# A change to a kernel

A Trainium2 kernel in raw Bass. Each change is traced through the code before it is run; then its result is given, and at the end why.

## The inputs

From the reference program:

~~~python
D_MODEL = 1024
BATCH = 1
SEQ = 512
DEPTH = 1
CTX_LEN = 256
GRID_W = 64
N_MIXERS = 2
EPS = 1e-6
N_MOD = 6
HG_EXPAND = 128
HG_HEADS = D_MODEL // HG_EXPAND
HG_DV = D_MODEL // HG_HEADS
HG_CHUNK = 64
N_HG_PROJ = 5
POOL_WINDOWS = (2, 4, 8, 16)
POOL_GROUPS = len(POOL_WINDOWS)
POOL_GDIM = D_MODEL // POOL_GROUPS
N_EXPERTS = 16
N_EXPERT_GROUPS = 4
EXPERTS_PER_GROUP = N_EXPERTS // N_EXPERT_GROUPS
TOP_K = 2
D_EXPERT = 256
DEPTH_2 = 2
CHUNK = 64
N_CONV_LAYERS = (DEPTH_2 + 1) // 2
N_GDN_LAYERS = DEPTH_2 // 2
CONV_WIDTH = 3
GDN_HEADS = 8
GDN_HEAD_DIM = D_MODEL // GDN_HEADS
GDN_QK_DIM = GDN_HEADS * GDN_HEAD_DIM
GDN_V_DIM = GDN_HEADS * GDN_HEAD_DIM
GDN_CONV_WIDTH = 4
GDN_IN_DIM = 2 * GDN_QK_DIM + 2 * GDN_V_DIM + 2 * GDN_HEADS
N_GROUPS = 8
EXPERTS_PER_GROUP_2 = 8
N_EXPERTS_2 = N_GROUPS * EXPERTS_PER_GROUP_2
D_EXPERT_2 = D_MODEL // 4
D_SHARED = D_MODEL // 2
MOE_BLOCK = 128
NORM_EPS = 1e-6
_drawn_inputs = setup_inputs
def setup_inputs(seed=0):
    out = dict(first_inputs(seed))
    for name, value in second_inputs(seed + 1).items():
        if name != "x":
            out[name + "_2"] = value
    return out
def setup_inputs(seed=0):
    import zlib
    import numpy as np
    out = dict(_drawn_inputs(seed))
    spreads = {}
    factors = {'ctx': 27.267,
     'c_ctx': 6.793,
     'hg_lb_bwd': 2.975,
     'gdn_norm_w_2': 14.11,
     'moe_group_b_2': 5.052,
     'moe_expert_b_2': 5.57,
     'hg_lb_fwd': 4.157}
    for name, (base, spread) in spreads.items():
        noise = np.random.default_rng([zlib.crc32(name.encode()), seed]).standard_normal(out[name].shape)
        drawn = base * np.exp(spread * noise) if base else spread * noise
        out[name] = __import__('jax').numpy.asarray(drawn.astype(out[name].dtype))
    for name, factor in factors.items():
        out[name] = (out[name] * factor).astype(out[name].dtype)
    return out
~~~

## The kernel

This version passes the check below. Parts that the changes do not touch are left out, as marked.

~~~python
F = 1024
NTOK = 512
NCTX = 256
EPS = 1e-6
class Dry:
    def __getattr__(self, name):
        return lambda *a, **k: self
    def __enter__(self):
        return self
    def __exit__(self, *a):
        return False
    def __gt__(self, other):
        return self
class Line:
# ... lines 15 to 18 left out
    def mark(self, *label):
        self.n += 1
        if label:
            self.marks[label] = (self.sem, self.n)
        return self.sem, 1
# ... lines 24 to 27 left out
    def wait_ge(self, *marks):
        for m in marks:
            if m is not None and m[1] > self.passed.get(m[0], 0):
                self.e.wait_ge(m[0], m[1])
                self.passed[m[0]] = m[1]
    def skip(self, before):
        if before:
            self.e.wait_ge(self.sem, before)
        if self.n > before:
            self.e.sem_inc(self.sem, self.n - before)
class Arrive:
    def __init__(self, sem, marks):
        self.sem, self.marks, self.n = sem, marks, 0
    def next(self, *label):
        self.n += 1
        if label:
            self.marks[label] = (self.sem, 16 * self.n)
        return self.sem, 16
    def skip(self, e, before):
        if before:
            e.wait_ge(self.sem, 16 * before)
        if self.n > before:
            e.sem_inc(self.sem, 16 * (self.n - before))
class Turn:
    def __init__(self, which, held):
        self.which, self.held, self.n = list(which), held, 0
    def take(self, done):
        i = self.which[self.n % len(self.which)]
        self.n += 1
        before, self.held[i] = self.held.get(i), done
        return i, before
def program(nc, I, out):
# ... lines 60 to 78 left out
    for at_, n in ((2048, 2 * 2048), (6 * 2048 + 1024, 1024), (AR0 + 30976, 1024), (2 * 2048, 2 * 2048), (4 * 2048, 4 * 2048), (AR0 + 23040, 2048), (AR0 + 29184, 512), *((AR0 + o, 4096) for o in (6144, 8192, 12288, 16384, 18432, 20480, 27136)),
                   *((AR0 + o, 6144) for o in (0, 17408, 23552))):
        with nc.sbuf_tensor(f"before{at_}", [128, at_], f32):
            with nc.sbuf_tensor(f"second{at_}", [128, n], f32r) as second[at_]:
                pass
    ring = sb("ring", [128, RINGN * 2048])
    ar = sb("arena", [128, 32256])
# ... lines 86 to 121 left out
    state = {}
    P, V, A, G = (Line(n, sem(n + "_done"), marks) for n in ("pe", "ve", "ac", "gp"))
    S = Line("sp", None, marks)
# ... lines 125 to 130 left out
    d_over = [[sem(f"d_over{j}_{i}") for i in range(n)] for j, n in enumerate((7, 8, 8))]
    def at(*label):
        m = marks.get(label)
        if m is None and not state["dry"]:
            raise KeyError(label)
        return m
# ... lines 137 to 144 left out
    def D(name):
        return state["d"][name]
# ... lines 147 to 150 left out
    def meet(line, name):
        line.wait_ge(*(at("end", name, o) for o in ("pe", "ve", "ac", "gp") if o != line.name), line.here())
    def bank(*label):
        return PS[:, bank_of.get(label, 0), :]
    def take(turn, *label, done=None):
        bank_of[label], before = turn.take(done or ("ev", *label))
        if before:
            P.wait_ge(at(*before))
        return PS[:, bank_of[label], :]
    def mm(o, l, r, st, sp):
        return P.e.matmul(o, l, r, start=st, stop=sp)
# ... lines 162 to 165 left out
    def tr(o, i):
        return P.e.transpose(o, i, ident[:, :])
# ... lines 168 to 175 left out
    def ts(o, a, s1, s2, op0, op1, *label):
        V.wait_ge(V.here())
        if s2 is None:
            V.e.tensor_scalar(o, a, s1, None, op0).then_inc(*V.mark(*label))
        else:
            V.e.tensor_scalar(o, a, s1, s2, op0, op1).then_inc(*V.mark(*label))
# ... lines 182 to 211 left out
    def load(turn, src, k, done, *label, n=2048):
        slot_of[label], before = turn.take(done)
        if before:
            S.wait_ge(at(*before))
        S.e.dma_start(unit(*label, k=k, n=n), src).then_inc(*state["ring"][slot_of[label]].next("ld", *label))
# ... lines 217 to 223 left out
    def high(done, *label):
        pair_of[label], before = state["pairs"]["turn"].take(done)
        A.wait_ge(at("ld", *label), at(*before) if before else None)
# ... lines 227 to 235 left out
    stage = view(16384, 4, 128)
# ... lines 237 to 252 left out
    for name, src in (("gnorm", I["hg_gnorm"][0]), ("rb", I["router_b"]),
                      ("gb0", I["moe_group_b_2"][0]), ("eb0", I["moe_expert_b_2"][0]),
                      ("gb1", I["moe_group_b_2"][1]), ("eb1", I["moe_expert_b_2"][1]),
                      ("alog", I["gdn_a_log_2"][0]), ("dt", I["gdn_dt_bias_2"][0])):
# ... lines 257 to 262 left out
    m1 = mod1[:, :].rearrange("p (f v) -> p f v", v=2)
    m2 = [mod2[:, 48 * i:48 * i + 48] for i in range(2)]
    rs = small[:, 64:80]
# ... lines 266 to 317 left out
    MODS = [(I["w_mod"][0], 0, 2, colA[:, BM:BM + 48], m1)]
# ... lines 319 to 323 left out
        which = MODS[n // 24][1]
# ... lines 325 to 342 left out
    def mod_ve(g):
        _, _, nv, bias, dest = MODS[g // 6]
# ... lines 345 to 351 left out
    def first_sp():
        S.e.dma_start(xc, I["ctx"][0].rearrange("(t p) d -> p t d", p=128)).then_inc(*D("xc").next("ld", "xc"))
        S.e.dma_start(xl, I["x"][0].rearrange("(t p) d -> p t d", p=128)).then_inc(*D("xl").next("ld", "xl"))
        S.wait_ge(at("stage0"))
        for j, r, src in STAGED:
            S.e.dma_start(stage[r:r + src.shape[0], j, :], src).then_inc(*D("stage").next("ld", "stage"))
        turn = slots(*range(8))
        for n in range(8):
            mod_sp(n, turn)
        for o, src in ROWS:
            S.e.dma_start(o, src.partition_broadcast(128)).then_inc(*D("rows").next("ld", "rows"))
    def first_pe():
        turn = state["all"] = banks(0, 1, 2, 4, 5, 6, 7)
        b = take(turn, "cols")
        P.wait_ge(at("ident"), at("ld", "stage"))
# ... lines 367 to 374 left out
        P.wait_ge(at("xn"))
# ... lines 376 to 382 left out
    def first_ve():
        V.e.memset(stage, 0.0).then_inc(*V.mark("stage0"))
# ... lines 385 to 390 left out
        V.wait_ge(at("rs"))
# ... lines 392 to 426 left out
        turn = slots(0, 1)
        turn.n = 1
# ... lines 429 to 436 left out
        turn = state["all"]
# ... lines 438 to 453 left out
        for d, c0 in enumerate((LF, LB)):
# ... lines 455 to 501 left out
    def value_gp():
# ... lines 503 to 506 left out
        for ne, c_, p in ((16, 128, 128),):
            o = y_ds[ne][ne * c_:, :]
            G.e.dma_start(o.rearrange("(t p) d -> p t d", p=p), bc(zrow[0:p].unsqueeze(1), o.shape[0] // p, F)).then_inc(*D("zero").next("zero"))
# ... lines 510 to 535 left out
    def half_sp(key, h, done):
        c0 = {"q": 0, 0: 2 * F, 1: 3 * F}[key] + 128 * h
        S.wait_ge(at(*done))
        S.e.dma_start(hraw[key], w_in[:, c0:c0 + 128].rearrange("(k p) n -> p k n", p=128)).then_inc(*D(f"z{key}" if key != "q" else "zq").next("ld", "h", key, h))
# ... lines 540 to 549 left out
        turn = slots(0, 4)
# ... lines 551 to 588 left out
    def scores_pe(it):
        d, i_ = it % 2, it % 2
        turn = state["body"]
# ... lines 592 to 596 left out
        bs = take(turn, "sc", it)
# ... lines 598 to 631 left out
        for _ in proj_pe(0):
# ... lines 633 to 635 left out
        for _ in proj_pe(1):
# ... lines 637 to 732 left out
        for _ in elem_ac(0):
# ... lines 734 to 816 left out
    def states_ve(it):
# ... lines 818 to 821 left out
        before = None
        for s0 in (0, 4):
# ... lines 824 to 826 left out
            for x_, t in enumerate(some):
# ... lines 828 to 833 left out
                else:
                    stt(dst, before, dec[i][:, t:t + 1], kv, ALU.mult, ALU.add, *label)
                before = dst
# ... lines 837 to 845 left out
    def hgrn_ve():
        splits_ve(0)
        splits_ve(1)
        for _ in elem_ve(0):
# ... lines 850 to 874 left out
        ab(ABS1[:, 32:48], colA[:, N2:N2 + 8], m1[:, :, 0], 3)
    def elem_gp(it):
        G.wait_ge(at("y", it), at("ev", "zl", it), G.here())
        gtt(T[3], T[0], T[2], ALU.subtract, "t3", it)
    def hgrn_gp():
        G.wait_ge(at("ps", "modt", 2), at("h2", 7), at("hg2lo", 7), at("hg2hi", 7), at("hclo", 3))
        for o in scT:
            fill(o, 0.0, "zz")
        for it in range(16):
            elem_gp(it)
    def transposed2_pe(src, name, turn, *before):
        P.wait_ge(*before)
        for k in range(8):
            b = take(turn, name, k)
            for t in range(4):
                i = tr(b[:, t * 128:(t + 1) * 128], src[:, t, k * 128:(k + 1) * 128])
            i.then_inc(*P.mark("ps", name, k))
    def transposed2_ve(dst, name, ab_=None, full=None):
        for k in range(9):
            if k < 8 and ab_ is not None and k % 2 == 0:
                V.wait_ge(at("ps", name, k))
                ts(full[:, k, :], bank(name, k), ab_[:, k:k + 1], ab_[:, 8 + k:9 + k], ALU.mult, ALU.add, "ev", name, k)
            if k:
                j = k - 1
                V.wait_ge(at("hi", name, j))
                tt(dst[1][:, j, :], full[:, j, :] if full is not None else bank(name, j), dst[0][:, j, :].bitcast(f32), ALU.subtract,
                   "lo" if full is not None else "ev", name, j)
    def transposed2_ac(dst, name, ab_=None, full=None):
        for k in range(9):
            if k < 8 and ab_ is not None and k % 2:
                A.wait_ge(at("ps", name, k))
                act(full[:, k, :], bank(name, k), ACT.Identity, "ev", name, k, scale=ab_[:, k:k + 1], bias=ab_[:, 8 + k:9 + k])
            if k:
                j = k - 1
                A.wait_ge(at("ps", name, j), at("ev", name, j) if full is not None else None)
                act(dst[0][:, j, :], full[:, j, :] if full is not None else bank(name, j), ACT.Copy, "hi", name, j)
    def row_gp(col, diag, name, *before):
        G.wait_ge(*before)
# ... lines 913 to 962 left out
    def gate_sp():
        turn = slots(0, 1)
# ... lines 965 to 967 left out
        S.wait_ge(at("ps", "g", 3, 1))
        S.e.dma_start(x, I["x"][0].rearrange("(t p) d -> p t d", p=128)).then_inc(*D("x").next("ld", "x"))
        turn = slots(2, 3, 0)
# ... lines 971 to 974 left out
    def turn_gated_pe(u, turn):
        P.wait_ge(at("gated", u))
        for k in (2 * u, 2 * u + 1):
            b = take(turn, "oT", k)
            for t in range(4):
                i = tr(b[:, t * 128:(t + 1) * 128], og[:, t, k * 128:(k + 1) * 128])
            i.then_inc(*P.mark("ps", "oT", k))
    def gate_pe():
        turn = state["all"]
# ... lines 984 to 1060 left out
    def gate_gp():
        G.end("hgrn")
        meet(G, "hgrn")
        row_gp(m1[:, 16:24, 0], view(10240, F), "g1row", at("gts"))
        G.wait_ge(G.here())
        for i, a in enumerate((ABS1[:, 32:48], abn[0][1], abn[1][1])):
            G.e.dma_start(ab_d[i].rearrange("s (k p) -> p s k", p=128), a.rearrange("p (s k) -> p s k", k=8),
                          allow_slow_non_contiguous=True).then_inc(*D("ab_d").next("ab_d"))
        G.wait_ge(at("ab_d"))
        for i, a in enumerate(abm):
            G.e.dma_start(a.rearrange("p (s k) -> p s k", k=8), ab_d[i].rearrange("s (p k) -> p s k", p=128),
                          allow_slow_non_contiguous=True).then_inc(*D("abp").next("ld", "abp"))
    XN, H2T = view(4096, 4, F), view(8192, 8, 512)
# ... lines 1074 to 1087 left out
    def square(src, c, *label):
        act(DIAG, src, ACT.Square, accum_out=rs[:, c:c + 1])
        rsqrt(rs[:, c:c + 1], F, *label)
    def norm_x(name, t):
        A.wait_ge(at("sq2", name, t))
        act(XN[:, t, :], x[:, t, :], ACT.Copy, "xn", name, t, scale=rs[:, 4 + t:5 + t])
# ... lines 1094 to 1099 stand in the diff
        tt(x[:, t, :], x[:, t, :], XN[:, t, :], ALU.add, "x", name, t)
    def tiles_ve(first, second):
        for i in range(5):
            if i < 4:
                first(i)
            if i:
                second(i - 1)
    def tiles_ac(name, first, after):
        for i in range(6):
            if i < 4:
# ... lines 1110 to 1116 stand in the diff
        square(x[:, t, :], 4 + t, "sq2", name, t)
    def norm1_ac():
        for t in range(4):
            A.wait_ge(at("x1", t))
            square(x[:, t, :], 4 + t, "sq2", "h", t)
# ... lines 1122 to 1140 left out
    def rows_ve(name, u):
        for p in range(2):
            V.wait_ge(at("ps", name, u, p))
            tt(XN[:, 2 * p:2 * p + 2, 256 * u:256 * u + 256], two(bank(name, u, p)), bc(GROW[:, 256 * u:256 * u + 256].unsqueeze(1), 2, 256), ALU.mult, "rows", name, u, p)
# ... lines 1145 to 1150 left out
    def add_rows_ve(proj, name, m):
        for t in range(4):
            V.wait_ge(at("ps", proj, "t", t))
            tt(XN[:, t, 512:1024], bank(proj, "t", t), GROW[:, 512:1024], ALU.mult, "rows", proj, "t", t)
# ... lines 1155 to 1159 left out
            red(rs[:, t:t + 1], ssq[:, t, 0:3], ALU.add, "ssq", name, t)
            V.wait_ge(at("sq", name, t))
            stt(x[:, t, :], XN[:, t, :], rs[:, t:t + 1], x[:, t, :], ALU.mult, ALU.add, "x", name, t)
# ... lines 1163 to 1166 left out
    def add_rows_ac(proj, name, m):
        for t in range(4):
# ... lines 1169 to 1173 left out
            rsqrt(rs[:, t:t + 1], F, "sq", name, t)
# ... lines 1175 to 1177 left out
    class Moe:
        def __init__(self, i, before, NE, ab_, weights, shared, gate_col, router):
            self.i, self.before, self.NE, self.ab, self.weights, self.shared = i, before, NE, ab_, weights, shared
            self.gate_col, self.router = gate_col, router
            self.G_, self.C, self.NTH, self.NOV = (1, 128, 3, 7) if i == 0 else (4, 32, 15, 32)
# ... lines 1183 to 1188 stand in the diff
            self.place = RT0
            self.wr = wrt[:, 0:8 * self.NR].rearrange("p (k n) -> p k n", n=self.NR)
            self.hs2 = [slice(self.W * h, self.W * h + self.W) for h in range(self.G_)]
            tmp, NB, NOV = self.tmp, self.NB, self.NOV
            self.R = self.G_ * self.C
            ng, eg = (4, 4) if i == 0 else (8, 8)
            self.eg = eg
            self.el, self.elm = tmp(4, NE), tmp(4, NE)
            self.oh = tmp(8, NE)
            self.M = tmp(5 * NE // 2).bitcast(bf16).rearrange("p (t n) -> p t n", n=NE)
            self.es, self.o1, self.c1 = (tmp(4, eg) for _ in range(3))
# ... lines 1200 to 1205 left out
            self.nov, self.ove, self.ovs, self.cn = (tmp(NE) for _ in range(4))
            self.pp, self.ee, self.oo, self.bb, self.ff, self.hh, self.rr, self.uu = (tmp(4, 2) for _ in range(8))
            if i == 0:
                self.yi = tmp(4, 2).bitcast(i32)
            else:
                self.tokf, self.ws = tmp(NB, 4), tmp(NB)
            self.tz, self.idx = tmp(NB), tmp(NB).bitcast(i32)
            self.ei, self.eii, self.nvi = tmp(NOV), tmp(NOV).bitcast(i32), tmp(1).bitcast(i32)
# ... lines 1214 to 1217 left out
            self.after = ("ps", {"h": "wo", "c": "co", "g": "go"}[before], 3, 1)
# ... lines 1219 to 1226 left out
    MO = [Moe(0, "h", 16, abm[0], (I["moe_w_gate"][0], I["moe_w_up"][0], I["moe_w_down"][0]), None, m1[:, 40:48, 0], [I["router_w"]])]
# ... lines 1228 to 1231 left out
    def maybe(line, cond, body, *arrivals):
        n0, passed, a0 = line.n, dict(line.passed), [a.n for a in arrivals]
        with line.e.If(cond):
            body()
        with line.e.Else():
            line.skip(n0)
            for a, b in zip(arrivals, a0):
                a.skip(line.e, b)
        line.passed = passed
    def count_of(m, line):
        line.wait_ge(at("ei", m.i))
        return line.e.value_load(m.nvi[0:1, 0:1], min_val=0, max_val=m.NOV)
    def overflow(m, line, count, body, *arrivals):
        def rest(j):
# ... lines 1246 to 1252 stand in the diff
        c = 0
        for src in m.router:
            n = src.shape[1]
# ... lines 1256 to 1264 stand in the diff
        ring_ = [state["ring"][i] for i in range(8)]
        for w in range(3):
            for h in range(m.G_):
                j = m.G_ * (n - m.NS) + h
                wt, k = m.weights[w], (8, 8, 2)[w]
                def fetch():
                    src = None
                    if not state["dry"]:
                        e = S.e.value_load(m.eii[0:1, j:j + 1], min_val=0, max_val=m.NE - 1)
                        src = wt[bass.ds(e, 1)].rearrange("a (p k) n -> p (a k) n", p=128)
                    load(turn, src, k, done_with(m, n, w), "m", m.i, n, w, h)
                if h:
# ... lines 1277 to 1284 stand in the diff
        load(slots(15 + h), src, 4, ("ps", "sh", m.i, p, w, h), "sh", m.i, p, w, h, n=1024)
    def shared_down_sp(m, j):
        load(slots((11, 8)[j]), m.shared[2][256 * j:256 * j + 256, :].rearrange("(k p) n -> p k n", p=128), 2, ("ps", "sd", m.i, 3, 1), "sd", m.i, j)
    def expert_sp(m, turn, n, w, h):
        load(turn, m.weights[w][m.G_ * n + h].rearrange("(p k) n -> p k n", p=128), 8, done_with(m, n, w), "m", m.i, n, w, h)
    def begin_sp(m, turn):
        free = ("ps", "cv", 11, 1) if m.i == 1 else ("ps", "rc", 7, 1)
        state["slots"].update({12: free, 13: free, 14: ("sq2", m.before, 3), 15: m.after, 16: m.after, 9: None, 10: None})
# ... lines 1293 to 1296 left out
        for q in range(2):
            piece_sp(m, q)
        for n, w, h in ((0, 1, 2), (0, 1, 3), (1, 0, 0), (1, 0, 1)):
            expert_sp(m, turn, n, w, h)
        S.wait_ge(at("xn_d", m.i), at("ps", "h2T", m.i, 3, 1))
# ... lines 1302 to 1304 left out
        for q in range(2, 4):
            piece_sp(m, q)
        for h in range(1, 4):
            expert_sp(m, turn, 1, 1, h)
    def moe_sp(m, turn):
        if m.shared:
            begin_sp(m, turn)
# ... lines 1312 to 1334 stand in the diff
        else:
            S.wait_ge(at("comb", m.i, 7))
    def turn_pe(m, n):
        turn = state["units"]
        ba, bb = take(turn, "ta", m.i, n), take(turn, "tb", m.i, n)
        P.wait_ge(at("xg", m.i, n))
# ... lines 1341 to 1347 stand in the diff
        for w, b in enumerate(b2):
            P.wait_ge(*(at("ld", "m", m.i, n, w, h) for h in range(m.G_)))
            us = [unit("m", m.i, n, w, h) for h in range(m.G_)]
            for k in range(8):
# ... lines 1352 to 1357 stand in the diff
        for f in range(2):
            i = tr(b[:, f * 128:(f + 1) * 128], AA[n % 2][:, f * 128:(f + 1) * 128])
        i.then_inc(*P.mark("ps", "hid", m.i, n))
    def down_pe(m, n):
        turn = state["units"]
        b2 = take(turn, "down", m.i, n, 0), take(turn, "down", m.i, n, 1)
        P.wait_ge(at("ev", "hid", m.i, n), *(at("ld", "m", m.i, n, 2, h) for h in range(m.G_)))
        us = [unit("m", m.i, n, 2, h, k=2) for h in range(m.G_)]
        for f, b in enumerate(b2):
            for k in range(2):
                for h in range(m.G_):
                    i = mm(b[m.hs2[h], :], AT[n % 2][:, k, m.hs2[h]], us[h][:, k, f * 512:(f + 1) * 512], k == 0, k == 1)
        i.then_inc(*P.mark("ps", "down", m.i, n))
    def combine_pe(m, n):
        P.wait_ge(at("W", m.i, n), at("ev", "down", m.i, n, 1))
        for t in range(4):
            for f in range(2):
                b = take(state["units"], "cm", m.i, n, t, f)
                for j in range(2):
                    i = mm(b, WT[:, 128 * t:128 * t + 128], YP[j][:, 512 * f:512 * f + 512], j == 0, j == 1)
                i.then_inc(*P.mark("ps", "cm", m.i, n, t, f))
    def shared_pe(m):
        turn = state["side"]
# ... lines 1381 to 1428 left out
    def positions_pe(m):
        b = take(state["units"], "pos", m.i)
        o = b[:, 0:5 * m.NE].rearrange("p (t n) -> p t n", n=m.NE)
# ... lines 1432 to 1438 left out
    def tokens_pe(m, name, n0, n1):
        b = take(state["units"], name, m.i, done=({"tok": "idx", "tok2": "idx2"}[name] if m.i == 0 else {"tok": "tokf", "tok2": "tokf2"}[name], m.i))
        o = b[0:m.R, 0:n1 - n0]
        op3, _, obp, obt = one_hots(m, n1 - n0)
# ... lines 1443 to 1454 left out
    def moe_pe(m):
        some, state["units"], state["side"] = banks(*range(7)), *((banks(*range(5), 7), banks(5, 6)) if m.shared else (banks(*range(6)), banks(6, 7)))
        take(banks(7), "L", m.i)
        for t in range(4):
            b2 = take(some, "h2T", m.i, t, 0), take(some, "h2T", m.i, t, 1)
            P.wait_ge(at("xn", m.before, t))
            for k in range(8):
                i = tr(b2[k // 4][:, (k % 4) * 128:(k % 4) * 128 + 128], XN[:, t, k * 128:(k + 1) * 128])
# ... lines 1463 to 1467 left out
        more = shared_pe(m) if m.shared else iter(())
        next(more, None)
        positions_pe(m)
        next(more, None)
        tokens_pe(m, "tok", 0, m.NS)
# ... lines 1473 to 1494 stand in the diff
                    shares_pe(m, "share2", m.NV)
            if n == m.row_at:
                row_pe(DIAG, ("row", m.i), state["side"])
# ... lines 1498 to 1509 stand in the diff
            hidden_pe(m, n)
            down_pe(m, n)
            if m.shared:
                combine_pe(m, n)
        overflow(m, P, count, one)
    def turn_ve(m, n):
        i, b = n % 2, bank("ta", m.i, n)
        V.wait_ge(at("ps", "turn", m.i, n), at("ps", "gu", m.i, n - 2, 1) if n > 1 else None)
        for k in range(4):
            ts(XGT[i][:, k, :], b[:, k * 128:(k + 1) * 128], m.ab[:, k:k + 1], m.ab[:, 8 + k:9 + k], ALU.mult, ALU.add, "ev", "ta", m.i, n)
# ... lines 1520 to 1523 left out
    def hidden_ve(m, n):
        V.wait_ge(at("ps", "hid", m.i, n), at("ps", "down", m.i, n - 2) if n > 1 else None)
        cp(AT[n % 2], bank("hid", m.i, n)[:, 0:256].rearrange("p (f s) -> p f s", s=128), "ev", "hid", m.i, n)
    def down_ve(m, n):
        if m.shared:
            for f in range(2):
                V.wait_ge(at("ps", "down", m.i, n), at("hi", "y", m.i, n, f))
                stt(YP[1][:, 512 * f:512 * f + 512], bank("down", m.i, n, f), m.ws[:, n:n + 1], YP[0][:, 512 * f:512 * f + 512].bitcast(f32),
                    ALU.mult, ALU.subtract, "ev", "down", m.i, n, f)
            return
        V.wait_ge(at("ps", "down", m.i, n), at("y", m.i, n - 2) if n > 1 else None)
        cp(YB[n % 2][:, 0:512], bank("down", m.i, n, 0), "ev", "down", m.i, n, 0)
# ... lines 1536 to 1538 left out
    def combine_ve(m, n):
        for t in range(4):
            for f in range(2):
                o, b = XN[:, t, 512 * f:512 * f + 512], bank("cm", m.i, n, t, f)
                V.wait_ge(at("ps", "cm", m.i, n, t, f))
                if n:
                    tt(o, b, o, ALU.add, "ev", "cm", m.i, n, t, f)
                else:
                    cp(o, b, "ev", "cm", m.i, n, t, f)
    def shared_ve(m):
# ... lines 1549 to 1556 left out
        for t in range(4):
            for n in range(2):
                o = XN[:, t, n * 512:(n + 1) * 512]
# ... lines 1560 to 1562 left out
    def steps(n):
        for _ in range(n):
            yield
    BIG = 1024.0
    def first_max(a, n, g, oh, mx, cand, mn=None, label=()):
# ... lines 1568 to 1570 left out
        mn = RTY[:, 0:g] if mn is None else mn
# ... lines 1572 to 1579 left out
    def unit_of(m):
        if m.G_ == 1:
# ... lines 1582 to 1586 left out
        V.e.tensor_single_scalar(hi, hi, m.G_ - 1, ALU.bitwise_and).then_inc(*V.mark())
        cp(m.ff, hi)
        tt(m.uu, m.ee, m.ff, ALU.subtract)
        ts(m.uu, m.uu, 1.0 / m.G_, None, ALU.mult, None)
        ts(m.ff, m.ff, float(m.C), None, ALU.mult, None)
    def unit_hots(m, n0, n1, *label):
        n = n1 - n0
        _, oba, obp, obt = one_hots(m, n)
# ... lines 1595 to 1622 left out
    def route_ve(m):
        NE, eg = m.NE, m.eg
# ... lines 1625 to 1646 left out
        V.e.tensor_tensor(four(m.elm), four(m.el), bc(m.ohg.unsqueeze(3), 4, NE // eg, eg), ALU.mult).then_inc(*V.mark())
# ... lines 1648 to 1671 left out
        index_ve(m, "tok", 0, m.NS, "idx")
    def gates_of_ve(m, step):
# ... lines 1674 to 1685 left out
        else:
# ... lines 1687 to 1690 left out
            ts(m.sgate, m.sgate, 1.0, None, ALU.add, None)
            recip(m.sgate, m.sgate)
            ts(v1, v2, 1.0, None, ALU.add, None)
# ... lines 1694 to 1696 left out
    def more_places_ve(m, step):
        NE, NTH, NOV = m.NE, m.NTH, m.NOV
        if step == 0:
            b = bank("pos", m.i)
            cp(m.cn, b[:, 4 * NE:5 * NE], "ev", "pos", m.i)
            V.wait_ge(at("ps", "tok", m.i))
            big = RTX[:, 1024:1024 + NE * NTH].rearrange("p (e n) -> p e n", n=NTH)
            tt(big, bc(m.cn.unsqueeze(2), NE, NTH), bc(m.th.unsqueeze(1), NE, NTH), ALU.is_gt)
            red(m.nov, big, ALU.add)
            V.wait_ge(V.here())
            V.e.tensor_tensor_scan(m.ove, ones[:, 0:NE], m.nov, 0.0, ALU.mult, ALU.add).then_inc(*V.mark())
            tt(m.ovs, m.ove, m.nov, ALU.subtract)
            cand = RTX[:, 1024:1024 + 8 * NE].rearrange("p (t e) -> p t e", e=NE)
            tt(cand, m.oh, bc(m.ovs.unsqueeze(1), 8, NE), ALU.mult)
            red(f8(m.oo), cand, ALU.add)
        elif step == 1:
# ... lines 1713 to 1717 left out
            ts(ff, bb, 1.0, None, ALU.min, None)
            stt(oo, bb, float(NE - 1), oo, ALU.add, ALU.add)
# ... lines 1720 to 1725 left out
            unit_hots(m, m.NS, m.NB)
            cp(m.rr, pp)
            row_hots(m, "ohtok2", m.i)
            if m.shared:
                shares_ve(m, "share2", m.NV)
        elif step == 2:
            big = RTX[:, 0:NOV * NE].rearrange("p (j e) -> p j e", e=NE)
            V.wait_ge(at("ps", "tok2", m.i))
            if m.shared:
                share_ve(m, "share2", m.NS, m.NB)
            tt(big, bc(m.ove.unsqueeze(1), NOV, NE), bc(iota[:, 0:NOV].unsqueeze(2), NOV, NE), ALU.is_le)
            red(m.ei, big, ALU.add)
            ts(m.eii, m.ei, float(NE - 1), None, ALU.min, None)
            cp(m.nvi, m.ove[:, NE - 1:NE], "ei", m.i)
            index_ve(m, "tok2", m.NS, m.NB, "idx2")
            if m.shared:
                columns_ve(m, m.NS, m.NB)
# ... lines 1743 to 1745 left out
    def moe_ve(m):
# ... lines 1747 to 1749 left out
        more = shared_ve(m) if m.shared else iter(())
        turn_ve(m, 0)
        gates_of_ve(m, 1)
        if m.shared:
            shares_ve(m, "share", m.NS)
            columns_ve(m, 0, m.NS)
# ... lines 1756 to 1787 stand in the diff
            turn_ve(m, n)
            gate_up_ve(m, n)
            hidden_ve(m, n)
            down_ve(m, n)
            if m.shared:
                combine_ve(m, n)
        overflow(m, V, count, one)
        def mix(t):
            if m.shared:
# ... lines 1797 to 1799 left out
            stt(XN[:, t, :], m.ybuf[2 * t + 1], m.w12[:, t, 1:2], XN[:, t, :], ALU.mult, ALU.add, "mix", m.i, t)
            tt(XN[:, t, :], XN[:, t, :], GROW, ALU.mult)
            tt(x[:, t, :], x[:, t, :], XN[:, t, :], ALU.add, "mix", m.i, t)
        def final(t):
# ... lines 1804 to 1810 stand in the diff
        for k in range(4, 8):
            act(XGT[i][:, k, :], b[:, (k - 4) * 128:(k - 3) * 128], ACT.Identity, "ev", "tb", m.i, n, scale=m.ab[:, k:k + 1], bias=m.ab[:, 8 + k:9 + k])
    def gate_up_ac(m, n):
        A.wait_ge(at("ps", "gu", m.i, n, 0), at("ev", "gu", m.i, n - 2, 1) if n > 1 else None)
        act(SG[n % 2], bank("gu", m.i, n, 0)[:, 0:256], ACT.Silu, "ev", "gu", m.i, n, 0)
    def down_ac(m, n):
        if m.shared:
            for f in range(2):
                A.wait_ge(at("ps", "down", m.i, n), at("ps", "cm", m.i, n - 1, 3, 1) if n else at("ev", "share", m.i), at("ev", "share2", m.i) if n >= m.NS else None)
                act(YP[0][:, 512 * f:512 * f + 512], bank("down", m.i, n, f), ACT.Copy, "hi", "y", m.i, n, f, scale=m.ws[:, n:n + 1])
            return
        A.wait_ge(at("ps", "down", m.i, n), at("y", m.i, n - 2) if n > 1 else None)
        act(YB[n % 2][:, 512:1024], bank("down", m.i, n, 1), ACT.Copy, "ev", "down", m.i, n, 1)
        A.wait_ge(at("ev", "down", m.i, n, 0), A.here())
        A.e.dma_start(m.y_d[128 * n:128 * n + 128, :], YB[n % 2]).then_inc(*D(f"y{n % 2}").next("y", m.i, n))
# ... lines 1826 to 1833 left out
    def h2T_ac(m, t):
        A.wait_ge(at("xn", m.before, t))
        A.e.dma_start(xn_d[128 * t:128 * t + 128, :], XN[:, t, :]).then_inc(*D(f"xn_d{m.i}").next("xn_d", m.i))
        A.wait_ge(at("ps", "h2T", m.i, t, 1))
        act(H2T[:, 4:8, t * 128:(t + 1) * 128], bank("h2T", m.i, t, 1).rearrange("p (k s) -> p k s", s=128), ACT.Copy, "ev", "h2T", m.i, t, 1)
    def moe_ac(m):
# ... lines 1840 to 1843 left out
        else:
            A.wait_ge(at("ps", "L", m.i))
            for k in range(8):
                act(H2T[:, k, :], H2T[:, k, :], ACT.Identity, "h2", m.i, k, scale=m.ab[:, k:k + 1], bias=m.ab[:, 8 + k:9 + k])
            A.wait_ge(at("v2", m.i))
            act(m.gl, m.gl, ACT.Exp)
            act(m.sgate, m.sgate, ACT.Exp, scale=-1.0)
# ... lines 1851 to 1876 stand in the diff
            tables()
            down_ac(m, n)
        overflow(m, A, count, one, D("y0"), D("y1"))
        name = f"m{m.i}"
        if m.i == 0:
            A.wait_ge(at("w12", m.i))
            for t in range(4):
                A.wait_ge(at("comb", m.i, 2 * t))
                act(XN[:, t, :], m.ybuf[2 * t], ACT.Copy, "a0", t, scale=m.w12[:, t, 0:1])
        def first(t):
            A.wait_ge(at("ev", "cm", m.i, m.NB - 1, t, 1) if m.shared else at("mix", m.i, t))
            square(x[:, t, :] if m.i == 0 else XN[:, t, :], t, "sq", name, t)
        def stored(t):
            A.wait_ge(at("x", name, t))
# ... lines 1891 to 1897 stand in the diff
            in_offset=bass.IndirectOffsetOnAxis(ap=m.idx[0:m.G_ * m.C, n:n + 1], axis=0),
            bounds_check=NTOK - 1, oob_is_err=False).then_inc(*d.next("xg", m.i, n))
    def moe_gp(m):
        G.wait_ge(at(*m.after))
# ... lines 1902 to 1908 stand in the diff
                row_gp(m.gate_col, DIAG, ("row", m.i))
            if n == 6 and m.i == 0:
                row_gp(colD[:, 64:72], DIAG, "frow", at("ps", ("row", m.i), 1))
        count = count_of(m, G)
        overflow(m, G, count, lambda n: gather_gp(m, n))
        if m.shared:
# ... lines 1915 to 1917 left out
        for i in range(8):
            G.e.indirect_dma_start(
                out=m.ybuf[i], out_offset=None, in_=m.y_d, in_offset=bass.IndirectOffsetOnAxis(ap=m.yi[:, i // 2, i % 2:i % 2 + 1], axis=0),
# ... lines 1921 to 1929 left out
    def weights_of(ws, mine):
        for n, w in enumerate(ws):
            if n + 1 < len(ws):
                mine(ws[n + 1])
# ... lines 1934 to 1937 left out
    def conv_sp():
        turn = slots(0, 1, 2, 3)
        for n, (p, s) in enumerate(TODO):
            load2(turn, cols_of(wc, F * s + 256 * p), "cv", n)
        for u in range(4):
            load2(turn, cols_of(I["conv_out_w_2"][0], 256 * u), "co", u)
        state["slots"].update({s: ("ps", "co", 3, 1) for s in (4, 5, 6, 7)})
    def conv_pe():
        turn = state["all"]
        transposed2_pe(XN, "c0", turn, at("xn", "m0", 3))
        for n, (p, s) in enumerate(TODO):
            wp = pair("cv", n)
            P.wait_ge(at("hi", "cv", n), at("lo", "cv", n))
            b2 = take(turn, "cv", n, 0), take(turn, "cv", n, 1)
            for f, b in enumerate(b2):
                c = slice(f * 128, (f + 1) * 128)
                for k in range(8):
                    P.wait_ge(at("hi", "c0", k), at("lo", "c0", k))
# ... lines 1956 to 1964 left out
    def conv_ve():
        low("cv", 0)
        transposed2_ve(hc2, "c0", abn[0][0], H2T)
        for n in weights_of(CVS, lambda w: low(*w)):
# ... lines 1969 to 1971 left out
            for f in range(2):
                ft = 2 * p + f
                b, u, y = bank("cv", n, f), U[f], YT[:, ft, :]
                if s == 2:
                    V.wait_ge(at("ps", "cv", n, f), at("ev", "cv", n - 1, f))
                    tt(u, CG[f], b, ALU.mult, "ev", "cv", n, f)
                    ts(y, u, cw(2, ft), None, ALU.mult, None)
# ... lines 1979 to 1995 left out
    def conv_ac():
# ... lines 1997 to 1999 left out
        transposed2_ac(hc2, "c0", abn[0][0], H2T)
        for n in weights_of(CVS, lambda w: high(last_of(w), *w)):
# ... lines 2002 to 2004 left out
            for f in range(2):
                ft = 2 * p + f
                if s == 1:
                    A.wait_ge(at("ps", "cv", n, f), at("ev", "cv", n - 2, f) if p else at("lo", "c0", 7))
# ... lines 2009 to 2019 left out
    def conv_gp():
        row_gp(gts[0][0], DIAG, "c0row", at("xn", "m0", 3))
    hG = part(8192), part(12288)
# ... lines 2023 to 2046 left out
    beta, gg, g1 = (tl(4, 8) for _ in range(3))
    gcP, gkP, beP, egP = (tl(8, 4) for _ in range(4))
    ea = tl(8)
    decs = tl(8, 8)
    Ts = [[[rtl(512) for _ in range(3)] for _ in range(2)],
# ... lines 2052 to 2055 left out
    DS, P4, P2, NT, NN, XX, XQ, DC = (rtl(8, 64) for _ in range(8))
# ... lines 2057 to 2065 left out
    graw = [ring[:, 1024 * i:1024 * i + 1024].rearrange("p (k n) -> p k n", k=8) for i in range(2)]
    gparts = [[second[2048][:, 2048 * i + 1024 * m:2048 * i + 1024 * m + 1024].rearrange("p (k n) -> p k n", k=8) for m in range(2)] for i in range(2)]
    def tile_of(j):
        s, h = GW[j]
        return Ts[h % 2][h // 4][s]
    def gates_first_pe():
        turn = state["all"]
        transposed2_pe(XN, "hG", turn, at("xn", "m1", 3))
        P.end("gdn")
        meet(P, "gdn")
        state["all"] = banks(3, 4, 5, 6, 7)
        b = take(state["all"], "ba")
        P.wait_ge(at("ld", "wba"), at("wba0"))
        for k in range(8):
            P.wait_ge(at("ev", "hG", k))
# ... lines 2081 to 2083 left out
    def gates_pe():
        turn = state["all"]
# ... lines 2086 to 2088 left out
        tr(b[:, 0:128], baT).then_inc(*P.mark("ps", "bat"))
# ... lines 2090 to 2094 left out
        for x_, (m, src) in enumerate(((mf, gg), (b64, gg), (ident, beta))):
            o = b[:, 32 * x_:32 * x_ + 32].rearrange("p (t c i) -> p t c i", c=2, i=4)
            for c in range(2):
                for g, hv in enumerate(HV):
                    i = mm(o[hv, :, c, :], m[:, 64 * c:64 * c + 64], src[:, :, 4 * g:4 * g + 4], True, True)
        i.then_inc(*P.mark("ps", "gc"))
        yield
    def gates_first_ve():
# ... lines 2103 to 2106 left out
        transposed2_ve(hG, "hG", abn[1][0], hGf)
    def gates_ve():
# ... lines 2109 to 2116 left out
        ts(beta, beta, 1.0, None, ALU.add, None)
        recip(beta, beta)
        V.wait_ge(at("g1"))
        ts(gg, gg, 0.0, None, ALU.max, None)
        tt(gg, gg, g1, ALU.add)
        V.wait_ge(at("ea"))
        ts(ea, ea, -1.0, None, ALU.mult, None)
# ... lines 2124 to 2137 left out
    def gates_first_ac():
        A.wait_ge(at("x", "m1", 3))
        A.e.dma_start(x_d.rearrange("(t p) d -> p t d", p=128), x).then_inc(*D("x_d").next("x_d"))
        A.end("gdn")
        meet(A, "gdn")
        transposed2_ac(hG, "hG", abn[1][0], hGf)
# ... lines 2144 to 2163 left out
        for _ in range(12):
# ... lines 2165 to 2167 left out
        for _ in range(8):
            next(N, None)
            next(U)
        for _ in N:
# ... lines 2172 to 2181 left out
        for _ in U:
            pass
    def heads_sp():
        for j, (s, h) in enumerate(GW):
            S.wait_ge(at("lo", "gw", j - 2) if j > 1 else at(*state["slots"][0]))
            c0 = F * s + 128 * h
            S.e.dma_start(graw[j % 2], wi[:, c0:c0 + 128].rearrange("(k p) n -> p k n", p=128)).then_inc(*D(f"z{j % 2}").next("ld", "gw", j))
    def units_pe():
        for j in range(32):
# ... lines 2191 to 2193 left out
            for k in range(8):
                P.wait_ge(at("hi", "hG", k), at("lo", "hG", k))
# ... lines 2196 to 2232 left out
        turn, T = state["sol"], Ts[i % 2]
# ... lines 2234 to 2393 left out
    def high_unit(j):
        A.wait_ge(at("ld", "gw", j), at("ps", "pre", j - 2) if j > 1 else at(*state["before gdn"][j]))
# ... lines 2396 to 2538 left out
        turn = state["all"] = banks(4, 5, 6, 7, 0, 1, 2, 3)
# ... lines 2540 to 2644 left out
    def gdn_sp():
        S.e.dma_start(WBA[:, :, 0:16], wi[:, 4096:4112].rearrange("(k p) n -> p k n", p=128), allow_slow_non_contiguous=True).then_inc(*D("wba").next("ld", "wba"))
# ... lines 2647 to 2651 left out
        S.wait_ge(*(at("end", "heads", o) for o in ("pe", "ve", "ac", "gp")))
        state["slots"][3] = None
        turn = slots(3, 0)
        for u in range(1, 4):
            load2(turn, cols_of(w_out, 256 * u), "go", u)
        S.wait_ge(at("lo", "oT2", 1, 3))
        S.e.dma_start(x, x_d.rearrange("(t p) d -> p t d", p=128)).then_inc(*D("x2").next("ld", "x2"))
# ... lines 2659 to 2698 left out
    def scalar(e):
# ... lines 2700 to 2711 left out
        e.wait_ge(d_sem["out"], 16 * D("out").n)
# ... lines 2713 to 2756 left out
~~~

## The check

Each version is built for the chip and then run in the instruction-level simulator with its race detector on. The run must end, and the outputs must be finite and agree with the reference within bounds. A version can fail by a data race, a semaphore race, a deadlock, NaN or inf, wrong values, a read of memory that it has not written, or a refusal by the build. The simulator fills memory that was never written with NaN and refuses most reads of bytes that still belong to an earlier tile. The race detector takes semaphore waits and drains, with what follows from them, as order. Queue order serves between TensorE's matmuls and transposes, except in the row-tile case below; on another engine it does not order a compute instruction's write after an earlier compute instruction's read, whatever the distance. It also counts as data races, when nothing orders them, two engines on one PSUM bank and 32-partition quadrant, reads included; two matmuls from different row tiles of one tiling mode into one bank and quadrant; and two Pool instructions in which different Q7 cores both read or both write the same 16 partitions, the cores being counted from each operand's start partition. A wait on an engine's compute instruction covers its earlier compute instructions. Most reads of SBUF or PSUM bytes last written under another tensor's name are refused, padding included.

## Change 1, to the kernel above

~~~diff
--- before.py
+++ after.py
@@ -1094,6 +1094,9 @@
     def norm_mixed_ve(name, t):
         V.wait_ge(at("sq2", name, t))
         ts(XN[:, t, :].rearrange("q (k p) -> q k p", k=8), x[:, t, :].rearrange("q (p k) -> q k p", k=8), rs[:, 4 + t:5 + t], None, ALU.mult, None, "xn", name, t)
+    def norm_x_ve(name, t):
+        V.wait_ge(at("sq2", name, t))
+        ts(XN[:, t, :], x[:, t, :], rs[:, 4 + t:5 + t], None, ALU.mult, None, "xn", name, t)
     def post_ve(name, t):
         V.wait_ge(at("sq", name, t))
         stt(XN[:, t, :], XN[:, t, :], rs[:, t:t + 1], GROW, ALU.mult, ALU.mult)
@@ -1110,7 +1113,7 @@
                 first(i)
             if 1 <= i <= 4:
                 after(i - 1)
-            if i >= 2 and name is not None:
+            if i >= 2 and name is not None and (name == "m0" or i % 2 == 0):
                 norm_x(name, i - 2)
     def again_ac(name, t):
         A.wait_ge(at("x", name, t))
@@ -1183,6 +1186,7 @@
             self.W = self.C
             self.NS, self.NV = NE // self.G_, self.NOV // self.G_
             self.NB = self.NS + self.NV
+            self.NP = self.NS + (0 if i else 2)
             self.y_d, self.NY = y_ds.get(NE), (NE + self.NOV) * self.C
             self.th = thr[:, 16:16 + self.NTH] if self.G_ == 1 else thr[:, 0:self.NTH]
             self.NR = 16 if i == 0 else 73
@@ -1246,7 +1250,8 @@
             body(m.NS + j)
             if j + 1 < m.NV:
                 maybe(line, count > m.G_ * (j + 1), lambda: rest(j + 1), *arrivals)
-        maybe(line, count > 0, lambda: rest(0), *arrivals)
+        j0 = m.NP - m.NS
+        maybe(line, count > m.G_ * j0, lambda: rest(j0), *arrivals)
     def router_sp(m):
         if m.i:
             S.wait_ge(at("ps", "L", m.i - 1))
@@ -1256,9 +1261,20 @@
             S.e.dma_start(m.wr[:, :, c:c + n], src.rearrange("(p k) n -> p k n", p=128), allow_slow_non_contiguous=True).then_inc(*D(f"router{m.i}").next("router", m.i))
             c += n
     def moe_load(m, turn, n, ws, hs_=None):
+        if n >= m.NS:
+            extra_load(m, turn, n, ws)
+            return
         for w in ws:
             for h in hs_ or range(m.G_):
                 load(turn, m.weights[w][m.G_ * n + h].rearrange("(p k) n -> p k n", p=128), (8, 8, 2)[w], done_with(m, n, w), "m", m.i, n, w, h)
+    def extra_load(m, turn, n, ws):
+        S.wait_ge(at("ei", m.i))
+        for w in ws:
+            src = None
+            if not state["dry"]:
+                e = S.e.value_load(m.eii[0:1, n - m.NS:n - m.NS + 1], min_val=0, max_val=m.NE - 1)
+                src = m.weights[w][bass.ds(e, 1)].rearrange("a (p k) n -> p (a k) n", p=128)
+            load(turn, src, (8, 8, 2)[w], done_with(m, n, w), "m", m.i, n, w, 0)
     def done_with(m, n, w):
         return ("ps", "down", m.i, n) if w == 2 else ("ps", "gu", m.i, n, w)
     def moe_load_more(m, turn, n, count):
@@ -1277,8 +1293,9 @@
                     maybe(S, count > j, fetch, *ring_)
                 else:
                     fetch()
+    SIDE = (1, 2, 1, 2, 2, 1, 2, 1, 0, 2, 2, 2, 2)
     def side_steps(n):
-        return 2 if n in (1, 3, 5, 12) else 1
+        return SIDE[n] if n < len(SIDE) else 0
     def piece_sp(m, q):
         p, w, h = q // 4, q // 2 % 2, q % 2
         src = m.shared[w][:, 256 * p:256 * p + 256].rearrange("(p h k) n -> p h k n", h=2, k=4)[:, h]
@@ -1312,23 +1329,23 @@
         else:
             moe_load(m, turn, 0, (0, 1))
             moe_load(m, turn, 1, (0, 1))
-        for n in range(m.NS):
-            if m.shared and n in (2, 3, 4, 6):
-                piece_sp(m, {2: 4, 3: 5, 4: 6, 6: 7}[n])
-            if m.shared and n in (5, 9):
-                if n == 5:
+        for n in range(m.NP):
+            if m.shared and 2 <= n <= 5:
+                piece_sp(m, n + 2)
+            if m.shared and n in (6, 8):
+                if n == 6:
                     state["slots"][11] = ("tokf2", m.i)
                 else:
                     state["slots"][8] = ("ps", "sh", m.i, 1, 1, 1)
-                shared_down_sp(m, n // 9)
+                shared_down_sp(m, n // 8)
             if n:
                 moe_load(m, turn, n - 1, (2,))
-            if 0 < n < m.NS - 1:
+            if 0 < n < m.NP - 1:
                 moe_load(m, turn, n + 1, (0, 1))
             if n == 4 and m.i < 2:
                 router_sp(MO[m.i + 1])
         count = count_of(m, S)
-        moe_load(m, turn, m.NS - 1, (2,))
+        moe_load(m, turn, m.NP - 1, (2,))
         overflow(m, S, count, lambda n: moe_load_more(m, turn, n, count), *(state["ring"][i] for i in range(8)))
         if m.shared:
             S.wait_ge(at("ps", "cm", m.i, m.NB - 1, 3, 1))
@@ -1341,7 +1358,7 @@
         for k in range(8):
             i = tr((ba, bb)[k // 4][:, (k % 4) * 128:(k % 4) * 128 + 128], XG[n % 3][:, k * 128:(k + 1) * 128])
         i.then_inc(*P.mark("ps", "turn", m.i, n))
-    def gate_up_pe(m, n):
+    def gate_up_pe(m, n, between=None):
         turn = state["units"]
         b2 = take(turn, "gu", m.i, n, 0), take(turn, "gu", m.i, n, 1)
         P.wait_ge(at("ev", "ta", m.i, n), at("ev", "tb", m.i, n))
@@ -1352,6 +1369,8 @@
                 for h in range(m.G_):
                     i = mm(b[m.hs2[h], 0:256], XGT[n % 2][:, k, m.C * h:m.C * h + m.W], us[h][:, k, :], k == 0, k == 7)
             i.then_inc(*P.mark("ps", "gu", m.i, n, w))
+            if between and w == 0:
+                next(between, None)
     def hidden_pe(m, n):
         b = take(state["units"], "hid", m.i, n)
         P.wait_ge(at("ev", "gu", m.i, n, 1))
@@ -1473,22 +1492,23 @@
         for _ in range(2):
             next(more, None)
         turn_pe(m, 0)
-        for n in range(m.NS):
-            gate_up_pe(m, n)
+        for n in range(m.NP):
+            early = int(n > 0 and side_steps(n) > 0)
+            gate_up_pe(m, n, more if early else None)
+            for _ in range(side_steps(n) - early):
+                next(more, None)
             if m.shared and n == 0:
                 shares_pe(m, "share", m.NS)
             if n:
                 hidden_pe(m, n - 1)
-            if m.shared is None and n + 1 < m.NS:
+            if m.shared is None and n + 1 < m.NP:
                 turn_pe(m, n + 1)
             if n:
                 down_pe(m, n - 1)
-            if m.shared and n + 1 < m.NS:
+            if m.shared and n + 1 < m.NP:
                 turn_pe(m, n + 1)
             if m.shared and n:
                 combine_pe(m, n - 1)
-            for _ in range(side_steps(n)):
-                next(more, None)
             if n == 1:
                 tokens_pe(m, "tok2", m.NS, m.NB)
                 if m.shared:
@@ -1498,12 +1518,12 @@
             if n == 6 and m.i == 0:
                 row_pe(DIAG, "frow", state["side"])
         count = count_of(m, P)
-        hidden_pe(m, m.NS - 1)
+        hidden_pe(m, m.NP - 1)
         for _ in more:
             pass
-        down_pe(m, m.NS - 1)
+        down_pe(m, m.NP - 1)
         if m.shared:
-            combine_pe(m, m.NS - 1)
+            combine_pe(m, m.NP - 1)
         def one(n):
             turn_pe(m, n)
             gate_up_pe(m, n)
@@ -1756,32 +1776,32 @@
             where_ve(m, 0)
             for _ in range(4):
                 next(more)
-        for n in range(m.NS):
+        for n in range(m.NP):
             gate_up_ve(m, n)
+            for _ in range(side_steps(n)):
+                next(more, None)
             if m.shared and n == 0:
                 share_ve(m, "share", 0, m.NS)
             if n:
                 hidden_ve(m, n - 1)
-            if m.shared is None and n + 1 < m.NS:
+            if m.shared is None and n + 1 < m.NP:
                 turn_ve(m, n + 1)
             if n:
                 down_ve(m, n - 1)
-            if m.shared and n + 1 < m.NS:
+            if m.shared and n + 1 < m.NP:
                 turn_ve(m, n + 1)
             if m.shared and n:
                 combine_ve(m, n - 1)
                 where_ve(m, n)
             if n < 2:
                 more_places_ve(m, n + 1)
-            for _ in range(side_steps(n)):
-                next(more, None)
         count = count_of(m, V)
-        hidden_ve(m, m.NS - 1)
+        hidden_ve(m, m.NP - 1)
         for _ in more:
             pass
-        down_ve(m, m.NS - 1)
+        down_ve(m, m.NP - 1)
         if m.shared:
-            combine_ve(m, m.NS - 1)
+            combine_ve(m, m.NP - 1)
         def one(n):
             if m.shared:
                 where_ve(m, n)
@@ -1804,7 +1824,13 @@
             V.wait_ge(at("sq", "m0", t))
             stt(x[:, t, :], x[:, t, :], rs[:, t:t + 1], FROW, ALU.mult, ALU.mult, "x", "m0", t)
         V.wait_ge(at("ev", ("row", m.i), 1), at("ev", "frow", 1) if m.i == 0 else None)
-        tiles_ve(mix, final if m.i == 0 else lambda t: post_ve(f"m{m.i}", t))
+        def after(t):
+            post_ve(f"m{m.i}", t)
+            if m.i == 1 and t == 3:
+                norm_x_ve("m1", 1)
+        tiles_ve(mix, final if m.i == 0 else after)
+        if m.i == 1:
+            norm_x_ve("m1", 3)
     def turn_ac(m, n):
         i, b = n % 2, bank("tb", m.i, n)
         A.wait_ge(at("ps", "turn", m.i, n), at("ps", "gu", m.i, n - 2, 1) if n > 1 else None)
@@ -1851,26 +1877,26 @@
             act(m.v12[:, :, 1], m.v12[:, :, 1], ACT.Exp, "v2e", m.i)
         more = shared_ac(m) if m.shared else iter(())
         turn_ac(m, 0)
-        for n in range(m.NS):
+        for n in range(m.NP):
             gate_up_ac(m, n)
-            if n == m.NS - 1:
+            for _ in range(4 * (n == 0) + side_steps(n)):
+                next(more, None)
+            if n == m.NP - 1:
                 for _ in more:
                     pass
                 tables()
-            if m.shared is None and n + 1 < m.NS:
+            if m.shared is None and n + 1 < m.NP:
                 turn_ac(m, n + 1)
             if n:
                 down_ac(m, n - 1)
-            if m.shared and n + 1 < m.NS:
+            if m.shared and n + 1 < m.NP:
                 turn_ac(m, n + 1)
-            for _ in range(4 * (n == 0) + side_steps(n)):
-                next(more, None)
             if n == m.row_at:
                 row_ac(GROW, ("row", m.i))
             if n == 6 and m.i == 0:
                 row_ac(FROW, "frow")
         count = count_of(m, A)
-        down_ac(m, m.NS - 1)
+        down_ac(m, m.NP - 1)
         def one(n):
             turn_ac(m, n)
             gate_up_ac(m, n)
@@ -1891,7 +1917,7 @@
             A.e.dma_start(out[0, t * 128:(t + 1) * 128, :], x[:, t, :]).then_inc(*D("out").next("out"))
         tiles_ac(name if m.i < 2 else None, first, (lambda t: again_ac(name, t)) if m.i < 2 else stored)
     def gather_gp(m, n):
-        d = D(f"xg{n % 3}") if n < m.NS else state["over"][m.i][n - m.NS]
+        d = D(f"xg{n % 3}") if n < m.NP else state["over"][m.i][n - m.NS]
         G.wait_ge(at("idx" if n < m.NS else "idx2", m.i), at("xn_d", m.i), at("zx", m.i), at("ps", "turn", m.i, n - 3) if n > 2 else None)
         G.e.indirect_dma_start(
             out=XG[n % 3][0:m.G_ * m.C], out_offset=None, in_=xn_d,
@@ -1902,7 +1928,7 @@
         fill(m.M[:, 4:5], 0.0, "mz", m.i)
         for o in XG:
             fill(o, 0.0, "zx", m.i)
-        for n in range(m.NS):
+        for n in range(m.NP):
             gather_gp(m, n)
             if n == (5 if m.shared else 3):
                 G.wait_ge(at("sq2", m.before, 3), at("ps", "gu", m.i, 1, 1) if m.shared else None)
~~~

### Trace

1. The hunks in order.
 - `norm_x_ve`: new V write of XN[:, t, :] with mark ("xn", name, t).
 - `tiles_ac`: A runs `norm_x` for every tile of "m0", but only at even i otherwise.
 - `NP`: 18 for Moe 0, 16 for Moe 1 and 2.
 - `overflow`: starts at j0 = 2 for Moe 0, 0 otherwise.
 - `moe_load`/`extra_load`: units 16 and 17 take their expert from `m.eii`; ring slots and ring semaphores.
 - `side_steps`: new table SIDE.
 - `moe_sp`: pieces 4 to 7 at n = 2..5, shared down at n = 6 and 8 (slots 11, 8).
 - `gate_up_pe`: one side step between w = 0 and w = 1 (side banks 5, 6).
 - `moe_pe`, `moe_ve`, `moe_ac`: loops to NP, side steps moved ahead of hidden/down.
 - V tail: `norm_x_ve("m1", 1)` after post 3, then `norm_x_ve("m1", 3)`.
 - `gather_gp`: xg semaphores up to NP.

2. Extra units of Moe 0. NS = 16, NV = 7, NB = 23, NP = 18. S loads w 0,1 of n+1 for 0 < n < 17, so n = 15 loads unit 16 and n = 16 loads unit 17. w = 2 of 16 goes at n = 17 and w = 2 of 17 after the loop. Each unit is loaded once. `overflow` then runs `rest(2)`, body(18), under count > 2. No unit is run twice or skipped on any engine, since all five use the same j0.

3. Is `m.eii` ready at `extra_load`? S waits at("ei", 0). V marks it on `cp(m.nvi, ...)`, issued after `ts(m.eii, m.ei, ...)`, and a wait on an instruction covers earlier ones. V does this at n = 1, S needs it at n = 15, so no cycle forms. If count is 0 or 1, `eii` is clamped to NE - 1 and the load stays in bounds.

4. Gathers. n = 16 uses xg1, n = 17 uses xg2. G waits "idx2" for them and ("ps", "turn", 0, 13) and (…, 14), and P's turn waited for those xg arrivals. The semaphore therefore has no other DMA in flight. Later units use over[0][2..6], within the seven of `d_over`. y0 and y1 increments for 16 and 17 follow waits on y 14 and y 15. Closed. The wait ordering the zero fill of the spare y rows is in left-out lines; not judged.

5. Side steps. The old schedule gave 16 + 4 = 20 steps; SIDE sums 1+2+1+2+2+1+2+1+0+2+2+2+2 = 20. With 4 preliminary steps, the cumulative count is 5, 7, 8, 10, 12, 13, 15, 16, 16, 18, 20, 22, 24 through n = 12. The bodies of the shared generators are left out. If each piece takes two steps, piece 6 (S at n = 4) waits for piece 4, steps 9 and 10, done at n = 3. Piece 7 (n = 5) waits for piece 5, steps 11 and 12, done at n = 4. Shared down 1 (n = 8) waits for step 16, done at n = 7. These agree, but the step size is an inference.

6. Could the early step deadlock? P runs it before gu(n, 1); V reaches its own steps only after gu(n, 1). P's early step may need V or A steps of iteration n - 1, whose remaining work (such as hidden n - 2, turn n, combine n - 2) asks nothing from gu(n, 1). It would hang if it needed V's same-numbered step, which no printed line shows. `between` for Moe 0 is `iter(())` with a default on `next`, harmless. For the row banks, A's `row_ac` at the end of the iteration frees them without later P work.

7. Norm split. For "m1", A's `tiles_ac` goes: i = 2: first(2), after(1), norm_x(0). i = 3: first(3), after(2), no norm. i = 4: after(3), then `i % 2 == 0` gives norm_x(2). i = 5: no norm. So A writes XN tiles 0 and 2, V writes 1 and 3. Are all four written? Yes.

8. Does V start too early? `norm_x_ve("m1", 1)` waits ("sq2", "m1", 1). Its x and rs inputs are then ready, and V's own `post_ve` of tile 1 is earlier. `norm_x_ve("m1", 3)` waits ("sq2", "m1", 3), marked by `square(x[:, t, :], 4 + t, "sq2", name, t)` in `again_ac`. That needs ("x", "m1", 3), which V marks in `post_ve` before it runs either norm. No cycle.

9. Who reads XN next? `gates_first_pe` calls `transposed2_pe(XN, "hG", turn, at("xn", "m1", 3))`. Its only data wait is `P.wait_ge(*before)`, then for k = 0 it reads `src[:, t, 0:128]` for t = 0..3. Before the change that mark was A's last norm, so it covered A's tiles 0 to 2 as well. Now the label belongs to V's semaphore.

10. Does V's mark imply A's norm_x(2)? V's last A wait is sq2 tile 3. A issues, at i = 4, `after(3)` (sq2 3) and only then `norm_x(2)`. Tile 0 was written at i = 2, before sq2 3, so it is covered. Tile 2 comes after sq2 3 and is not covered by anything V waited for.

11. Could another P wait cover it? `take` waits only for evacuation marks of earlier bank holders, work that precedes the XN normalisation. `P.end("gdn")` and `meet(P, "gdn")` stand after the transposes. A's `meet` in `gates_first_ac` orders A, not P. So A's ACT write of XN[:, 2, :] and P's transpose read of XN[:, 2, 0:128] have no order. The engines run independently, as the Trainium skill's page "Trainium Architecture — The Big Picture" states: unsynced concurrent access to one memory is a hazard.

12. The Moe 0 consumers, `conv_pe` and its `row_gp` with at("xn", "m0", 3), keep A's mark since all four tiles stay on A. Moe 2 passes name None and V's norm is guarded by m.i == 1. Only Moe 1's hand-off is affected.

13. Weighing. The extra units and gathers close on printed lines; the side schedule is consistent but partly unseen. The missing order between A's `norm_x("m1", 2)` and the hG transposes is present on every schedule for a detector that follows semaphores. The expected first failure is a data race on XN tile 2; a hang in the side steps ranks second.

Verdict before the run: it fails with a data race (chance of passing: 4 in 100).

### Result

The version failed with a data race.

~~~text
RaceCondition: Single-core race (core 0)
READ(arena) without proper synchronization with prior op WRITE(arena) which is Activation instruction #855, but this READ is only synchronized with Activation instructions through #854.
Prior Instruction I-32480 : ACT Activation wait:S[ac_done]>=914 out=[dt.float32@arena_set+6144:[[32256, 128], [1, 1024]]] in=[dt.float32@arena_set+2048:[[32256, 128], [1, 1024]], 0, dt.float32@small_set+70:[[256, 128], [1, 1]], 0] func=ActivationFunctionType.Copy  update:S[ac_done]++1
Current Instruction I-15936 :  PE Matmult out=[dt.float32@PS_set+3328:[[4096, 128], [1, 128]]] in=[dt.float32@ident_set:[[128, 128], [1, 128]], dt.float32@arena_set+6144:[[32256, 128], [1, 128]]] start_tensor_calc=True stop_tensor_calc=True is_transpose=True tile_size=(128, 128) tile_position=(0, 0) 
~~~

## Trying a fix

Steps 9 to 11 found this. The ACT write at arena+6144 is XN tile 2 (4096 + 2*1024), scaled by small+70, `rs[:, 6]`; the PE transpose reads its first 128 columns. PE is ordered only through Activation #854, while `norm_x("m1", 2)` is #855. The transposes need A's last mark besides V's.

~~~diff
--- before.py
+++ after.py
@@ -2097,5 +2097,5 @@
     def gates_first_pe():
         turn = state["all"]
-        transposed2_pe(XN, "hG", turn, at("xn", "m1", 3))
+        transposed2_pe(XN, "hG", turn, at("xn", "m1", 2), at("xn", "m1", 3))
         P.end("gdn")
         meet(P, "gdn")
~~~

The mark of tile 2 is A's and covers tile 0; the mark of tile 3 is V's and covers tile 1. With both waits every XN tile is ordered before the hG transposes. A's norm waits for nothing from these transposes, so no cycle forms. The risk left is a left-out reader that still takes V's mark for all four tiles, or a fault later in the gdn part or Moe 2 that the race hid. Both look small. Chance of passing: 88 in 100.

The patched version passed the check.

The run confirms that A's tile 2 mark beside V's tile 3 mark orders the XN reads of the hG transposes. The patched version was not run on a chip. The patch cures the fault: it adds a wait on A's last write, where the split took that order away, and keeps the whole change. It gives up only the overlap of the first transposes with that write. No other printed place needs mending.

## Why change 1 failed

A wait on one engine's compute mark covers that engine's earlier compute instructions, and of another engine only what the marking engine's waits had covered, directly or through other waits. Before the change A normalised the four tiles of `"m1"` in order, so the one mark of the last tile covered them all.

A chip is exposed too: the engines are independent and only semaphores order them, so P could read old or partly written values. How often the timing would expose it is not run.

The trace in hindsight. Steps 9 and 10 decided it, and both hold: the label passed to V's semaphore, and A's last norm follows the square that V waited for. Step 10's claim that tile 0 is covered fits as well. The side-step schedule of steps 5 and 6 rested on left-out generator bodies. The possible hang in the side steps, ranked second in step 13, has no support: the patched version keeps that schedule and passes. The extra units and gathers of steps 2 to 4 pass there too, in the simulator only, and no run tested them alone.

To carry over. When a loop of tile writes on one engine is split over two, find every consumer that waits only for the last tile's mark, and check that the other engine's last write is ordered before it too, by a wait of its own or through a wait of the marking engine. A wait by the marking engine on an earlier instruction of the other does not cover that write.
